# A change to a kernel

A Trainium2 kernel in raw Bass. Each change is traced through the code before it is run; then its result is given, and at the end why.

## The inputs

From the reference program:

~~~python
D_MODEL = 1024
BATCH = 1
SEQ = 2048
DEPTH = 1
CHUNK = 64
SSD_EXPAND = 2
SSD_INNER = SSD_EXPAND * D_MODEL
SSD_HEADDIM = 64
SSD_HEADS = SSD_INNER // SSD_HEADDIM
SSD_GROUPS = 4
SSD_STATE = 128
SSD_CONV = 4
SSD_CONV_DIM = SSD_INNER + 2 * SSD_GROUPS * SSD_STATE
DT_MIN = 0.001
DT_MAX = 0.1
SC_WIDTH = D_MODEL
SC_CONV = 3
N_BRANCHES = 2
_S0 = SSD_INNER
_S1 = _S0 + SSD_CONV_DIM
_S2 = _S1 + SSD_HEADS
_S3 = _S2 + SC_WIDTH
_S4 = _S3 + SC_WIDTH
_S5 = _S4 + SC_WIDTH
IN_DIM = _S5 + N_BRANCHES * D_MODEL
IN_SPLITS = (_S0, _S1, _S2, _S3, _S4, _S5)
N_EXPERTS = 32
TOP_K = 4
EXPERT_FF = D_MODEL
SWIGLU_LIMIT = 7.0
SWIGLU_ALPHA = 1.702
DN_ALPHA = (2.0 * DEPTH) ** 0.25
DN_BETA = (8.0 * DEPTH) ** -0.25
LN_EPS = 1e-5
RMS_EPS = 1e-5
N_ADA = 6
kernel_name = 'hybrid_ssd_shortconv_moe_deepnorm'
_drawn_inputs = setup_inputs
def setup_inputs(seed: int = 0) -> dict:
    key = jax.random.key(seed)
    ks = jax.random.split(key, 26)
    L, D = DEPTH, D_MODEL
    def nrm(k, shape, scale):
        return jax.random.normal(k, shape, jnp.float32) * scale
    dt0 = jnp.exp(jax.random.uniform(ks[7], (L, SSD_HEADS), jnp.float32,
                                     minval=math.log(DT_MIN), maxval=math.log(DT_MAX)))
    return {
        'x': nrm(ks[0], (BATCH, SEQ, D), 1.0),
        'c': nrm(ks[1], (BATCH, D), 1.0),
        'w_ada': nrm(ks[2], (L, D, N_ADA * D), D ** -0.5),
        'b_ada': nrm(ks[3], (L, N_ADA * D), 0.02),
        'w_in': nrm(ks[4], (L, D, IN_DIM), D ** -0.5),
        'conv_ssd_w': nrm(ks[5], (L, SSD_CONV, SSD_CONV_DIM), SSD_CONV ** -0.5),
        'conv_ssd_b': nrm(ks[6], (L, SSD_CONV_DIM), 0.02),
        'dt_bias': dt0 + jnp.log(-jnp.expm1(-dt0)),
        'a_log': jnp.log(jax.random.uniform(ks[8], (L, SSD_HEADS), jnp.float32, minval=1.0, maxval=16.0)),
        'd_skip': 1.0 + nrm(ks[9], (L, SSD_HEADS), 0.02),
        'ssd_norm_w': 1.0 + nrm(ks[10], (L, SSD_INNER), 0.02),
        'w_ssd_out': nrm(ks[11], (L, SSD_INNER, D), DN_BETA * SSD_INNER ** -0.5),
        'conv_short_w': nrm(ks[12], (L, SC_CONV, SC_WIDTH), SC_CONV ** -0.5),
        'w_short_out': nrm(ks[13], (L, SC_WIDTH, D), DN_BETA * SC_WIDTH ** -0.5),
        'b_gate': nrm(ks[14], (L, N_BRANCHES * D), 0.02),
        'w_o': nrm(ks[15], (L, D, D), DN_BETA * D ** -0.5),
        'ln1_g': 1.0 + nrm(ks[16], (L, D), 0.02),
        'ln1_b': nrm(ks[17], (L, D), 0.02),
        'w_router': nrm(ks[18], (L, D, N_EXPERTS), D ** -0.5),
        'b_router': nrm(ks[19], (L, N_EXPERTS), 0.01),
        'w_gu': nrm(ks[20], (L, N_EXPERTS, D, 2 * EXPERT_FF), D ** -0.5),
        'b_gu': nrm(ks[21], (L, N_EXPERTS, 2 * EXPERT_FF), 0.02),
        'w_down': nrm(ks[22], (L, N_EXPERTS, EXPERT_FF, D), DN_BETA * EXPERT_FF ** -0.5),
        'b_down': nrm(ks[23], (L, N_EXPERTS, D), 0.02),
        'ln2_g': 1.0 + nrm(ks[24], (L, D), 0.02),
        'ln2_b': nrm(ks[25], (L, D), 0.02),
    }
def setup_inputs(seed=0):
    import zlib
    import numpy as np
    out = dict(_drawn_inputs(seed))
    spreads = {}
    factors = {'conv_ssd_b': 8.0,
     'd_skip': 25.625,
     'ssd_norm_w': 24.592,
     'b_gate': 8.0,
     'b_router': 4.356,
     'b_gu': 8.0,
     'b_down': 8.0,
     'ln2_g': 8.285,
     'ln2_b': 8.033}
    for name, (base, spread) in spreads.items():
        noise = np.random.default_rng([zlib.crc32(name.encode()), seed]).standard_normal(out[name].shape)
        drawn = base * np.exp(spread * noise) if base else spread * noise
        out[name] = __import__('jax').numpy.asarray(drawn.astype(out[name].dtype))
    for name, factor in factors.items():
        out[name] = (out[name] * factor).astype(out[name].dtype)
    return out
~~~

## The kernel

This version passes the check below. Parts that the changes do not touch are left out, as marked.

~~~python
import math
from contextlib import ExitStack
import concourse.bass as bass
from concourse import mybir
F32 = mybir.dt.float32
F32R = mybir.dt.float32r
I32 = mybir.dt.int32
F16 = mybir.dt.float16
U32 = mybir.dt.uint32
ALU = mybir.AluOpType
ACT = mybir.ActivationFunctionType
AX = mybir.AxisListType
P = 128
D = 1024
SEQ = 2048
KD = D // P
TT = SEQ // P
INNER = 2 * D
HEADS = 32
HD = 64
# ... lines 21 to 25 left out
EXPERTS = 32
TOPK = 4
# ... lines 28 to 33 left out
BANK = 512
# ... lines 35 to 42 left out
ROW_Q = ROW_Z + N_Z
ROW_GATE = ROW_Q + N_SC
N_ROWS = ROW_GATE + N_GATE
MOE_TILES = SEQ * TOPK // P + EXPERTS
# ... lines 47 to 55 left out
def wait(eng, sem, value):
    if isinstance(value, int) and value <= 0:
        return
    eng.wait_ge(sem, value)
def apart(eng, S):
    eng.sem_inc(S.passed, 1)
# ... lines 62 to 85 left out
        self.eng, self.sem, self.n, self.k = eng, sem, 0, 0
# ... lines 87 to 94 left out
def stack(ctx, nc, phase):
    def sb(name, shape, dt=F32):
        return ctx.enter_context(nc.sbuf_tensor(f"{phase}_{name}", shape, dt))
    def ps(name, shape, dt=F32):
        return ctx.enter_context(nc.psum_tensor(f"{phase}_ps_{name}", shape, dt))
# ... lines 100 to 106 left out
class Rows:
    GROUP = 4
# ... lines 109 to 111 left out
    PARTS = 2 * KD
    def __init__(self, ctx, nc, S, sem):
        sb, ps = stack(ctx, nc, "mod")
        self.bias = [sb(f"bias{g}", [P, BANK]) for g in range(2)]
        self.heads = S.heads
        self.dt_hi, self.dt_lo = (sb(f"dt_{n}", [P, KD, HEADS], F32R) for n in ("hi", "lo"))
        self.psR = ps("row", [P, BANK])
# ... lines 119 to 133 left out
def steps_of(pe, M, h_hi, h_lo, cols, ks=range(KD)):
# ... lines 135 to 140 left out
def project_bank(pe, S, w_hi, w_lo, h_hi, h_lo, b, ks=range(KD)):
    cols = slice(b * BANK, (b + 1) * BANK)
# ... lines 143 to 146 left out
def front(nc, A, S, sem, sems, M, h_hi, h_lo):
    with ExitStack() as ctx:
        sb, ps = stack(ctx, nc, "nin")
        R = 4
        GROUP = 4
# ... lines 152 to 155 left out
        PARTS = M.PARTS
# ... lines 157 to 169 left out
        KH = KD // 2
# ... lines 171 to 177 left out
        halves, stats, sqrt_done, inverse, normed, transposed, modulated, rounded, split = (
            sem(f"nin_{n}") for n in ("halves", "stats", "sqrt", "inverse", "normed", "transposed", "modulated", "rounded", "split"))
# ... lines 180 to 267 left out
                def turn(t):
                    pe.wait_ge(normed, t + 1)
                    for half in range(2):
                        wait(pe, modulated, 2 * t + half - 1)
                        for k in range(KH):
                            m = half * KH + k
                            last = pe.transpose(psT[half][:, k, :], xt[t % R][:, m * P:(m + 1) * P], S.ident[:])
                        last.then_inc(transposed, 1)
# ... lines 276 to 403 left out
        sb, ps = stack(ctx, nc, "dec")
# ... lines 405 to 497 left out
        sb, _ = stack(ctx, nc, "prj")
        TB = SEQ // BANK
# ... lines 500 to 520 left out
        S.yo, S.late = S.kept("y", [P, 2, BANK]), S.kept("late", [P, 3, BANK])
# ... lines 522 to 524 left out
        sb, ps = stack(ctx, nc, "prj")
        TB = SEQ // BANK
# ... lines 527 to 533 left out
        stored = sems("prj_stored", 2)
# ... lines 535 to 711 left out
def scan_tiles(nc, A, S, sem, sems, h_hi, h_lo, w_hi, w_lo, gb, w_split, done, load_w, round_w, split_w):
    with ExitStack() as ctx:
        sb, ps = stack(ctx, nc, "ssd")
        GT = HG * HD // P
        UNITS = GROUPS * TT
        TB = SEQ // BANK
        BANKS = N_LATE * TB
        STEPS = 3 * KD
# ... lines 720 to 1011 left out
def branches(nc, A, S, sem, sems):
    with ExitStack() as ctx:
        sb, ps = stack(ctx, nc, "brn")
        KY, KQ = INNER // P, KD
        ITEMS = KY + KQ
        NU = D // P
        TB = SEQ // BANK
        NRAW, NSQ = 8, 4
        SECOND = 16
# ... lines 1021 to 1027 stand in the diff
        w = S.brn_w
        w_hi = [sb(f"w_hi{i}", [P, ITEMS, P], F32R) for i in range(2)]
# ... lines 1030 to 1042 stand in the diff
                "part_a", "part_b", "scaled", "combined", "gates_on"))
        def middle(eng, tb, fn):
            with eng.Fori(1, NU // 2 - 1) as r:
                for s in range(2):
                    fn(r * 2 + (tb * NU + s), r * 2 + s, s)
# ... lines 1048 to 1050 left out
        with nc.Block() as block:
            @block.sync
            def _(sp):
# ... lines 1054 to 1068 left out
                def load_items(tb, items):
                    for j in items:
                        i = tb * ITEMS + j
                        src = S.y_d[j * P:(j + 1) * P] if j < KY else S.rows_d[(ROW_Q + j - KY) * P:(ROW_Q + j - KY + 1) * P]
                        if i >= NRAW:
                            sp.wait_ge(low, i - NRAW + 1)
                            if (i - NRAW) % ITEMS < KY:
                                squares = (i - NRAW) // ITEMS * KY + (i - NRAW) % ITEMS + 1
# ... lines 1077 to 1079 left out
                for tb in range(TB):
# ... lines 1081 to 1095 left out
                    if tb + 1 < TB:
                        load_items(tb + 1, range(NRAW))
                    load(tb * NU + NU - 1, NU - 1, 1, tb)
                sp.wait_ge(low, TB * ITEMS)
                apart(sp, S)
                sp.wait_ge(squared, TB * KY)
# ... lines 1102 to 1120 stand in the diff
                    middle(pool, tb, lambda u, n, s: store(u, n, s, tb))
# ... lines 1122 to 1127 stand in the diff
                    wait(act, unit_done, u - 1)
                    for c in range(W3):
                        act.wait_ge(w_in[c], 16 * u + 16)
                        act.copy(w_hi[s][:, c * KD:(c + 1) * KD, :], w[c][:]).then_inc(w_rounded, 1)
# ... lines 1132 to 1145 stand in the diff
                            round_w(tb * NU + 1, 1, 1)
                        if j < KY:
                            act.activation(hi[:, j, :], raw[j % NRAW], ACT.Identity, scale=nw[:, j:j + 1]).then_inc(rounded, 1)
                            wait(act, summed, tb * KY + j - NSQ + 1)
                            act.activation(sq[j % NSQ], raw[j % NRAW], ACT.Square).then_inc(squared, 1)
# ... lines 1151 to 1155 left out
                    wait(act, combined, tb * NU)
                    act.activation(rstd, psQ[:], ACT.Sqrt, bias=S.eps[:], scale=1.0 / INNER).then_inc(root_done, 1)
                    for s in range(2):
                        open_gates(tb * NU + s, s, s)
                    middle(act, tb, weights_and_gates)
# ... lines 1161 to 1169 stand in the diff
                    for c in range(W3):
                        part = slice(c * KD, (c + 1) * KD)
                        dve.wait_ge(w_rounded, W3 * u + c + 1)
                        dve.tensor_tensor(w_lo[s][:, part, :], w[c][:], w_hi[s][:, part, :].bitcast(F32), ALU.subtract).then_inc(w_split, 1)
# ... lines 1174 to 1180 stand in the diff
                    dve.tensor_tensor(ta[s][:], ta[s][:], gates[s][:, 0, :], ALU.mult).then_inc(scaled, 1)
# ... lines 1182 to 1187 stand in the diff
                    if j == 0:
                        wait(dve, ss_done, tb)
                        dve.tensor_copy(sqs[:], sq[0]).then_inc(summed, 1)
                    else:
                        dve.wait_ge(summed, i)
                        dve.tensor_tensor(sqs[:], sqs[:], sq[j % NSQ], ALU.add).then_inc(summed, 1)
                def items(tb, js):
                    for j in js:
                        dve.wait_ge(rounded, tb * ITEMS + j + 1)
                        if j < KY:
                            dve.scalar_tensor_tensor(out=lo[:, j, :], in0=raw[j % NRAW], scalar=nw[:, j:j + 1],
                                                     in1=hi[:, j, :].bitcast(F32), op0=ALU.mult, op1=ALU.subtract).then_inc(low, 1)
                        else:
                            dve.tensor_tensor(lo[:, j, :], raw[j % NRAW], hi[:, j, :].bitcast(F32), ALU.subtract).then_inc(low, 1)
                        if 0 < j <= KY:
                            add_square(tb, j - 1)
# ... lines 1204 to 1213 stand in the diff
                    dve.wait_ge(rstd_ready, tb + 1)
                    with dve.Fori(0, NU // 2 - 1) as r:
# ... lines 1216 to 1223 stand in the diff
                    wait(pe, combined, u - 1)
                    for k in range(ITEMS):
# ... lines 1226 to 1249 left out
def mix_out(nc, A, S, sem, sems):
    with ExitStack() as ctx:
        sb, ps = stack(ctx, nc, "mix")
# ... lines 1253 to 1256 left out
        g1, sh2, sc2 = sb("g1", [P, D]), sb("sh2", [P, D]), sb("sc2", [P, D])
        wo = S.wo
# ... lines 1259 to 1265 stand in the diff
            return [sb(f"{name}{i}", shape, dt) for i in range(R)]
        wr = sb("w_router", [P, KD, EXPERTS])
        br = sb("b_router", [P, EXPERTS])
# ... lines 1269 to 1271 left out
        hT = [wo[i][:].rearrange("p (k t) -> p k t", k=KD) for i in range(2)]
# ... lines 1273 to 1280 stand in the diff
        past = [sb(f"past{i}", [P, EXPERTS], F16) for i in range(C)]
        ranks = sb("ranks", [P, TOPK, EXPERTS])
        par_in, wo_rounded, wo_split = (sem(f"mix_{n}") for n in ("params", "wo_rounded", "wo_split"))
# ... lines 1284 to 1295 stand in the diff
            def _(sp):
                def load_wo(k):
# ... lines 1298 to 1307 stand in the diff
                    sp.dma_start(xt[t % R][:], A["x"][t * P:(t + 1) * P, :]).then_inc(x_in[t % R], 16)
# ... lines 1309 to 1312 left out
                sp.dma_start(wr[:], A["w_router_t"].rearrange("p (k n) -> p k n", k=KD)).then_inc(par_in, 16)
                for dst, name in ((lg, "ln1_g"), (lb, "ln1_b"), (br, "b_router")):
                    sp.dma_start(dst[:], A[name][0].partition_broadcast(P)).then_inc(par_in, 16)
                for dst, i in ((sc2, ADA_SC2), (sh2, ADA_SH2)):
# ... lines 1317 to 1332 stand in the diff
                pool.wait_ge(made, 3)
                pool.affine_select(out=strict[:], in_=ones[:], pattern=[[1, P]], compare_op=ALU.is_gt, fill=0.0,
                                   base=0, channel_multiplier=-1).then_inc(made, 1)
                def store(t):
                    s = t % R
                    pool.wait_ge(x1_ready, t + 1)
                    apart(pool, S)
                    pool.dma_start(S.x1_d[t * P:(t + 1) * P, :], x1[s][:]).then_inc(x1_out[s], 16)
                    pool.wait_ge(h_ready, t + 1)
# ... lines 1342 to 1378 stand in the diff
            @block.tensor
            def _(pe):
# ... lines 1381 to 1401 stand in the diff
                    for half in range(2):
                        wait(pe, h_kept, 2 * (t - 1) + half + 1)
                        for k in range(KH):
# ... lines 1405 to 1452 stand in the diff
                        dve.wait_ge(par_in, 112)
                    dve.wait_ge(x_in[s], 16 * (t // R + 1))
                    parts = 1 if t < TT - 1 else 2
                    for part in range(parts):
                        cols = slice(part * D // parts, (part + 1) * D // parts)
                        dve.wait_ge(mixed, 2 * t + part + 3 - parts)
# ... lines 1459 to 1462 left out
                def first_moments(t):
                    s = t % R
                    for half in range(2):
                        dve.wait_ge(summed, t + 1 + (half if t == TT - 1 else 0))
                        dve.bn_stats(st[s][:, half, :], r[:, half * BANK:(half + 1) * BANK]).then_inc(halves, 1)
                def first_centre(t):
                    s = t % R
                    dve.wait_ge(halves, 2 * (t + 1))
                    apart(dve, S)
                    dve.bn_aggr(mv[s][:], st[s][:]).then_inc(stats, 1)
                    dve.wait_ge(stats, t + 1)
                    dve.scalar_tensor_tensor(out=r[:], in0=r[:], scalar=mv[s][:, 0:1], in1=lg[:], op0=ALU.subtract,
                                             op1=ALU.mult).then_inc(centred1, 1)
                def first_scale(t):
                    s = t % R
                    dve.wait_ge(root1, t + 1)
                    dve.reciprocal(rs[s][:], sd[s][:]).then_inc(inv1, 1)
                    dve.wait_ge(inv1, t + 1)
                    dve.wait_ge(centred1, t + 1)
                    wait(dve, x1_out[s], 16 * (t // R))
                    dve.scalar_tensor_tensor(out=x1[s][:], in0=r[:], scalar=rs[s][:], in1=lb[:], op0=ALU.mult,
                                             op1=ALU.add).then_inc(x1_ready, 1)
                def second_moments(t):
                    s = t % R
                    dve.wait_ge(x1_ready, t + 1)
                    for half in range(2):
                        dve.bn_stats(st2[s][:, half, :], x1[s][:, half * BANK:(half + 1) * BANK]).then_inc(halves2, 1)
                def second_centre(t):
                    s = t % R
                    dve.wait_ge(halves2, 2 * (t + 1))
                    apart(dve, S)
                    dve.bn_aggr(mv2[s][:], st2[s][:]).then_inc(stats2, 1)
                    dve.wait_ge(stats2, t + 1)
                    wait(dve, h_out[s], 16 * (t // R))
                    wait(dve, turned, 2 * (t - R + 1))
                    dve.scalar_tensor_tensor(out=xn[s][:], in0=x1[s][:], scalar=mv2[s][:, 0:1], in1=sc2[:], op0=ALU.subtract,
                                             op1=ALU.mult).then_inc(centred2, 1)
                def second_scale(t):
                    s = t % R
                    dve.wait_ge(root2, t + 1)
                    dve.reciprocal(rs2[s][:], sd2[s][:]).then_inc(inv2, 1)
                    dve.wait_ge(inv2, t + 1)
                    dve.wait_ge(centred2, t + 1)
                    dve.scalar_tensor_tensor(out=xn[s][:], in0=xn[s][:], scalar=rs2[s][:], in1=sh2[:], op0=ALU.mult,
                                             op1=ALU.add).then_inc(h_ready, 1)
# ... lines 1508 to 1516 left out
                def which_f(t):
                    dve.wait_ge(choice, CHOICE * t + 2)
                    dve.tensor_copy(idxf[:], idx[:, 0:TOPK]).then_inc(choice, 1)
                def flags(t):
                    if t == 0:
                        dve.wait_ge(made, 4)
                    dve.wait_ge(choice, CHOICE * t + 3)
                    dve.tensor_tensor(S.hot[:, t, :, :], idxf[:].unsqueeze(2).to_broadcast([P, TOPK, EXPERTS]),
                                      iota_e[:].unsqueeze(1).to_broadcast([P, TOPK, EXPERTS]), ALU.is_equal).then_inc(choice, 1)
                def choose(t):
                    dve.wait_ge(choice, CHOICE * t + 4)
                    with nc.allow_low_precision("counts up to 4"):
                        dve.tensor_reduce(S.chosen[:, t, :], S.hot[:, t, :, :].rearrange("p k e -> p e k"), AX.X, ALU.add).then_inc(choice, 1)
                def add_past(t):
                    dve.wait_ge(choice, CHOICE * t + 5)
                    wait(dve, ranked, t - C + 2)
                    dve.tensor_tensor(past[(t + 1) % C][:], past[t % C][:], S.chosen[:, t, :], ALU.add).then_inc(choice, 1)
                def weigh(t):
# ... lines 1535 to 1587 stand in the diff
    with ExitStack() as ctx:
        sb, ps = stack(ctx, nc, "rt")
        E = EXPERTS
# ... lines 1591 to 1752 left out
        sb, ps = stack(ctx, nc, "moe")
# ... lines 1754 to 1768 left out
        rows = sb("rows", [P, D])
        tok_i = sb("tok_i", [P, 1], I32)
        psG = ps("gu", [P, F2])
# ... lines 1772 to 1776 left out
        x_in, stored, homed = sem("moe_x"), sem("moe_stored"), sem("moe_homed")
# ... lines 1778 to 2057 left out
def combine(nc, A, S, sem, sems, out):
    with ExitStack() as ctx:
        sb, ps = stack(ctx, nc, "fin")
        R = 6
        Y = 4
        B = 4
# ... lines 2064 to 2079 left out
        g2_in, ln_in, bdn_in, alpha_ready, bdn_gated, copied, bdn_high, bdn_ready, turned, dense_high, dense_ready, taken, gated, added, \
            halves, stats, root, inverse, normed, ready = (sem(f"fin_{n}") for n in (
                "g2", "ln", "b_dn", "alpha", "b_dn_gated", "copied", "b_dn_high", "b_dn_ready", "turned", "dense_high", "dense_ready",
                "taken", "gated", "added", "halves", "stats", "root", "inverse", "normed", "ready"))
        row_in, stored = sems("fin_rows", R), sems("fin_stored", Y)
        with nc.Block() as block:
# ... lines 2086 to 2107 left out
            def _(pe):
# ... lines 2109 to 2113 left out
                for t in range(TT):
# ... lines 2115 to 2118 left out
                    for c in range(D // BANK):
                        cols = slice(c * BANK, (c + 1) * BANK)
                        pe.matmul(psB[t % B][:, cols], alpha[:], S.rows_of(t)[:, cols], start=True, stop=False)
                    pe.wait_ge(gated, t + 1)
                    for c in range(D // BANK):
                        cols = slice(c * BANK, (c + 1) * BANK)
# ... lines 2125 to 2129 left out
                    for c in range(D // BANK):
                        cols = slice(c * BANK, (c + 1) * BANK)
# ... lines 2132 to 2197 left out
def build(nc, A, out):
    with ExitStack() as top:
        in_use = []
        def sem(name):
            in_use.append(nc.alloc_semaphore(name=name))
            return in_use[-1]
# ... lines 2204 to 2207 left out
        def sems(name, n):
            return [sem(f"{name}{i}") for i in range(n)]
        def dram(name, shape, dt=F32):
            return nc.dram_tensor(name, shape, dt).ap()
        S = Shared()
        S.passed = nc.alloc_semaphore(name="passed")
        S.ada_d = dram("ada_scratch", (1, 4 * D))
# ... lines 2215 to 2221 stand in the diff
        S.sum_d = dram("sum_scratch", (SEQ + P, D))
        S.dense_d = dram("dense_scratch", (SEQ * EXPERTS, 1))
        sb, _ = stack(top, nc, "keep")
        S.ident = sb("ident", [P, P])
        S.tri = sb("tri", [P, P])
        S.ones = sb("ones", [P, P])
        S.eps = sb("eps", [P, 1])
        S.bank_stores, S.y_stores = N_LATE * SEQ // BANK // 3, GROUPS * TT // 2
        S.y_out, S.bank_out, S.brn_w_in = ([nc.alloc_semaphore(name=f"{name}{i}") for i in range(n)]
                                           for name, n in (("y_out", 2), ("bank_out", 3), ("brn_w", 3)))
# ... lines 2232 to 2235 left out
        S.prj_w = kept("w0", [P, KD, P])
        S.brn_w, S.w0 = [S.prj_w], []
# ... lines 2238 to 2240 left out
        S.w_hi0, S.w_lo0 = S.w0
        with ExitStack() as ctx:
# ... lines 2243 to 2249 left out
            with ExitStack() as hctx:
                sb, _ = stack(hctx, nc, "h")
                h_hi = sb("hi", [P, KD, SEQ], F32R)
                h_lo = sb("lo", [P, KD, SEQ], F32R)
# ... lines 2254 to 2257 left out
                _, ps = stack(first_psum, nc, "prj")
# ... lines 2259 to 2271 left out
        sb, _ = stack(top, nc, "keep")
        S.probs = sb("probs", [P, TT * TOPK])
        S.logits = sb("logits", [P, TT * EXPERTS])
        S.dense = S.logits
        S.slot_token = sb("slot_token", [P, MOE_COLS], I32)
        S.slot_home = sb("slot_home", [P, MOE_COLS], I32)
        S.slot_prob = sb("slot_prob", [P, MOE_COLS], I32)
        S.expert = sb("expert", [P, MOE_COLS], I32)
        S.fresh = sb("fresh", [P, MOE_COLS], I32)
# ... lines 2281 to 2290 stand in the diff
            def routed(name, shape, dt=F32):
                return routing.enter_context(nc.sbuf_tensor(f"route_{name}", shape, dt, side="right"))
            S.hot, S.chosen = routed("hot", [P, TT, TOPK, EXPERTS], F16), routed("chosen", [P, TT, EXPERTS], F16)
            S.top, S.rank, S.count = routed("top", [P, TT, 8]), routed("rank", [P, TT * TOPK]), routed("count", [P, EXPERTS])
            mix_out(nc, A, S, sem, sems)
        S.spent = in_use[:]
        in_use.clear()
        sb, _ = stack(top, nc, "keep")
        S.w_gu = [sb(f"w_gu{c}", [P, D * 2 * FF // GU_ROWS]) for c in range(GU_ROWS // P)]
        S.gu_in, S.x1_in = sems("gu_in", len(S.w_gu)), sems("x1_in", len(S.w_gu))
        S.dense_out = sem("dense_out")
        S.rows_of = lambda t: S.w_gu[t // 4][:, t % 4 * D:(t % 4 + 1) * D]
# ... lines 2303 to 2308 left out
def layouts(i):
# ... lines 2310 to 2319 left out
    def col_tiles(w, width=P):
        rows, n = w.shape
# ... lines 2322 to 2368 left out
~~~

## The check

Each version is built for the chip and then run in the instruction-level simulator with its race detector on. The run must end, and the outputs must be finite and agree with the reference within bounds. A version can fail by a data race, a semaphore race, a deadlock, NaN or inf, wrong values, a read of memory that it has not written, or a refusal by the build. The simulator fills memory that was never written with NaN and refuses most reads of bytes that still belong to an earlier tile. The race detector takes semaphore waits and drains, with what follows from them, as order. Queue order serves between TensorE's matmuls and transposes, except in the row-tile case below; on another engine it does not order a compute instruction's write after an earlier compute instruction's read, whatever the distance. It also counts as data races, when nothing orders them, two engines on one PSUM bank and 32-partition quadrant, reads included; two matmuls from different row tiles of one tiling mode into one bank and quadrant; and two Pool instructions in which different Q7 cores both read or both write the same 16 partitions, the cores being counted from each operand's start partition. A wait on an engine's compute instruction covers its earlier compute instructions. Most reads of SBUF or PSUM bytes last written under another tensor's name are refused, padding included.

## Change 1, to the kernel above

~~~diff
--- before.py
+++ after.py
@@ -1021,7 +1021,7 @@
         raw = [S.wo[i // 2][:, i % 2 * BANK:(i % 2 + 1) * BANK] for i in range(NRAW)]
         hi = sb("hi", [P, ITEMS, BANK], F32R)
         lo = sb("lo", [P, ITEMS, BANK], F32R)
-        sq = [S.m[i // 2][:, i % 2 * BANK // P:(i % 2 + 1) * BANK // P, :].rearrange("p k t -> p (k t)") for i in range(NSQ)]
+        sq = [S.squares[i // 2][:, i % 2 * BANK // P:(i % 2 + 1) * BANK // P, :].rearrange("p k t -> p (k t)") for i in range(NSQ)]
         sqs = sb("sq_sum", [P, BANK])
         rstd = S.late[:, 2, :]
         W3 = ITEMS // KD
@@ -1030,13 +1030,13 @@
         w_lo = [sb(f"w_lo{i}", [P, ITEMS, P], F32R) for i in range(2)]
         gates = [S.yo, S.late[:, 0:2, :]]
         ta, stored = S.ta, S.mixin_out
-        tb_ = [sb(f"tb{i}", [P, BANK]) for i in range(2)]
+        tb_ = S.tb
         nw = sb("norm_w", [P, KY])
         psA = [ps(f"a{i}", [P, BANK]) for i in range(2)]
         psB = [ps(f"b{i}", [P, BANK]) for i in range(2)]
         psQ = ps("squares", [P, BANK])
         raw_in, w_in, gates_in = sems("brn_raw", NRAW), S.brn_w_in, sems("brn_gates", 2)
-        squared = sem("brn_squared")
+        squared, out_rounded, out_split = sem("brn_squared"), sem("brn_out_rounded"), sem("brn_out_split")
         nw_in, rounded, low, summed, w_rounded, w_split, item_used, unit_done, ss_done, root_done, rstd_ready, part_a, \
             part_b, scaled, combined, gates_on = (sem(f"brn_{n}") for n in (
                 "nw", "rounded", "low", "summed", "w_rounded", "w_split", "item_used", "unit", "ss", "root", "rstd",
@@ -1102,19 +1102,13 @@
                 apart(sp, S)
                 for k, dst in enumerate(S.wo):
                     sp.dma_start(dst[:], A["w_o"][k * P:(k + 1) * P, :]).then_inc(S.wo_in[k], 16)
-                sp.wait_ge(summed, TB * KY)
-                apart(sp, S)
-                for s in range(2):
-                    sp.wait_ge(stored[s], 16 * NU // 2)
-                    apart(sp, S)
-                for t, dst in enumerate(S.m):
-                    sp.dma_start(dst[:], S.mixin_d[:, t * P:(t + 1) * P].rearrange("(k p) t -> p k t", p=P)).then_inc(S.m_in[t], 16)
             @block.gpsimd
             def _(pool):
                 def store(u, n, s, tb):
-                    pool.wait_ge(combined, u + 1)
+                    pool.wait_ge(out_split, u + 1)
                     apart(pool, S)
-                    pool.dma_start(S.mixin_d[bass.ds(n * P, P), tb * BANK:(tb + 1) * BANK], ta[s][:]).then_inc(stored[s], 16)
+                    for part, src in zip(S.mixin_d, (tb_[s], ta[s])):
+                        pool.dma_start(part[bass.ds(n * P, P), tb * BANK:(tb + 1) * BANK], src[:]).then_inc(stored[s], 16)
                 for tb in range(TB):
                     for s in range(2):
                         store(tb * NU + s, s, s, tb)
@@ -1122,6 +1116,13 @@
                     if tb + 1 < TB:
                         store(tb * NU + NU - 2, NU - 2, 0, tb)
                         store(tb * NU + NU - 1, NU - 1, 1, tb)
+                pool.wait_ge(summed, TB * KY)
+                apart(pool, S)
+                for s in range(2):
+                    pool.wait_ge(stored[s], 32 * NU // 2)
+                    apart(pool, S)
+                for dst, part in zip(S.m, S.mixin_d):
+                    pool.dma_start(dst[:], part[:, 0:P].rearrange("(k p) t -> p k t", p=P).bitcast(F32R)).then_inc(S.m_in[0], 16)
             @block.scalar
             def _(act):
                 def round_w(u, n, s):
@@ -1132,14 +1133,22 @@
                 def open_gates(u, n, s):
                     act.wait_ge(gates_in[s], 16 * (u - s) + 32)
                     act.activation(gates[s][:], gates[s][:], ACT.Sigmoid).then_inc(gates_on, 1)
+                def round_out(u, s):
+                    act.wait_ge(combined, u + 1)
+                    act.copy(tb_[s][:].bitcast(F32R), ta[s][:]).then_inc(out_rounded, 1)
                 def weights_and_gates(u, n, s):
                     round_w(u, n, s)
                     open_gates(u, n, s)
+                    round_out(u - 2, s)
                 act.wait_ge(nw_in, 16)
                 for tb in range(TB):
                     round_w(tb * NU, 0, 0)
+                    if tb:
+                        round_out(tb * NU - 2, 0)
                     for j in range(ITEMS):
                         i = tb * ITEMS + j
+                        if tb and j == SECOND + 4:
+                            round_out(tb * NU - 1, 1)
                         act.wait_ge(raw_in[j % NRAW], 16 * (i // NRAW + 1))
                         wait(act, item_used, (tb - 1) * ITEMS + j + 1 if tb else 0)
                         if j == ITEMS - 4:
@@ -1161,9 +1170,11 @@
                     ends(tb, weights_and_gates)
                 for s in range(2):
                     u, n = TB * NU - 2 + s, NU - 2 + s
-                    act.wait_ge(combined, u + 1)
+                    round_out(u, s)
+                    act.wait_ge(out_split, u + 1)
                     apart(act, S)
-                    act.dma_start(S.mixin_d[n * P:(n + 1) * P, (TB - 1) * BANK:TB * BANK], ta[s][:]).then_inc(S.last_out, 16)
+                    for part, src in zip(S.mixin_d, (tb_[s], ta[s])):
+                        act.dma_start(part[n * P:(n + 1) * P, (TB - 1) * BANK:TB * BANK], src[:]).then_inc(S.last_out, 16)
             @block.vector
             def _(dve):
                 def split_w(u, n, s):
@@ -1174,7 +1185,7 @@
                 def combine(u, n, s):
                     dve.wait_ge(unit_done, u + 1)
                     dve.wait_ge(gates_on, u + 1)
-                    wait(dve, stored[s], 8 * (u - s))
+                    wait(dve, stored[s], 16 * (u - s))
                     dve.tensor_tensor(ta[s][:], psA[s][:], rstd, ALU.mult).then_inc(part_a, 1)
                     dve.tensor_tensor(tb_[s][:], psB[s][:], gates[s][:, 1, :], ALU.mult).then_inc(part_b, 1)
                     dve.wait_ge(part_a, u + 1)
@@ -1182,6 +1193,9 @@
                     dve.wait_ge(part_b, u + 1)
                     dve.wait_ge(scaled, u + 1)
                     dve.tensor_tensor(ta[s][:], ta[s][:], tb_[s][:], ALU.add).then_inc(combined, 1)
+                def split_out(u, s):
+                    dve.wait_ge(out_rounded, u + 1)
+                    dve.tensor_tensor(ta[s][:].bitcast(F32R), ta[s][:], tb_[s][:], ALU.subtract).then_inc(out_split, 1)
                 def add_square(tb, j):
                     i = tb * KY + j
                     dve.wait_ge(squared, i + 1)
@@ -1204,10 +1218,14 @@
                 dve.wait_ge(nw_in, 16)
                 for tb in range(TB):
                     split_w(tb * NU, 0, 0)
+                    if tb:
+                        split_out(tb * NU - 2, 0)
                     items(tb, range(SECOND))
                     if tb:
                         combine(tb * NU - 1, NU - 1, 1)
                     items(tb, range(SECOND, ITEMS))
+                    if tb:
+                        split_out(tb * NU - 1, 1)
                     split_w(tb * NU + 1, 1, 1)
                     dve.wait_ge(root_done, tb + 1)
                     dve.reciprocal(rstd, rstd).then_inc(rstd_ready, 1)
@@ -1216,8 +1234,11 @@
                         for s in range(2):
                             combine(r * 2 + (tb * NU + s), r * 2 + s, s)
                             split_w(r * 2 + (tb * NU + s + 2), r * 2 + s + 2, s)
+                            split_out(r * 2 + (tb * NU + s), s)
                     combine(tb * NU + NU - 2, NU - 2, 0)
+                split_out(TB * NU - 2, 0)
                 combine(TB * NU - 1, NU - 1, 1)
+                split_out(TB * NU - 1, 1)
             @block.tensor
             def _(pe):
                 def unit(u, n, s, first=None, last=False):
@@ -1259,7 +1280,11 @@
         NWO = len(wo)
         def pair(name, shape, dt=F32):
             return [sb(f"{name}{i}", shape, dt) for i in range(2)]
-        mt, mt_hi, mt_lo = S.m, pair("m_hi", [P, KD, P], F32R), pair("m_lo", [P, KD, P], F32R)
+        NM = 3
+        mt_hi, mt_lo = ([S.m[n]] + [sb(f"m_{name}{i}", [P, KD, P], F32R) for i in range(1, NM)] for n, name in enumerate(("hi", "lo")))
+        hp = pair("partial", [P, P])
+        GROUPED = P // EXPERTS
+        pick = sb("pick", [P, EXPERTS])
         R = 4
         C = 4
         def ring(name, shape, dt=F32):
@@ -1273,8 +1298,8 @@
         psM = [ps(f"m{i}", [P, D]) for i in range(2)]
         KH = KD // 2
         psT = [ps(f"t{i}", [P, KH, P]) for i in range(2)]
-        psL = ps("logits", [P, BANK])
-        psR = ps("rank", [P, TT * EXPERTS])
+        psG, psL = ps("grouped", [P, BANK]), ps("logits", [P, BANK])
+        counts = psG[:, P:P + EXPERTS]
         iota_e = sb("iota_e", [P, EXPERTS])
         idx, idxf = sb("idx", [P, 8], U32), sb("idxf", [P, TOPK])
         strict, ones = sb("strict", [P, P], F16), sb("ones", [P, P], F16)
@@ -1284,12 +1309,12 @@
         wo_in, t_in = S.wo_in, S.m_in
         x1_out, h_out = sems("mix_x1_out", R), sems("mix_h_out", R)
         x_in = sems("mix_x_in", R)
-        made, choice, ranked, weighed, rank_kept, counted = (sem(f"mix_{n}") for n in (
-            "made", "choice", "ranked", "weighed", "rank_kept", "counted"))
+        made, choice, ranked, weighed, rank_kept, counted, grouped, partial, picks = (sem(f"mix_{n}") for n in (
+            "made", "choice", "ranked", "weighed", "rank_kept", "counted", "grouped", "partial", "picks"))
         CHOICE = 6
-        m_rounded, m_split, mixed, gated, summed, halves, stats, root1, inv1, centred1, x1_ready, halves2, stats2, \
+        mixed, gated, summed, halves, stats, root1, inv1, centred1, x1_ready, halves2, stats2, \
             root2, inv2, centred2, h_ready, turned, h_kept, routed, logits = (sem(f"mix_{n}") for n in (
-                "m_rounded", "m_split", "mixed", "gated", "summed", "halves", "stats", "root1", "inv1", "centred1",
+                "mixed", "gated", "summed", "halves", "stats", "root1", "inv1", "centred1",
                 "x1", "halves2", "stats2", "root2", "inv2", "centred2", "h", "turned", "h_kept", "routed", "logits"))
         with nc.Block() as block:
             @block.sync
@@ -1298,10 +1323,6 @@
                     wait(sp, wo_split, k - NWO + 1)
                     apart(sp, S)
                     sp.dma_start(wo[k % NWO][:], A["w_o"][k * P:(k + 1) * P, :]).then_inc(wo_in[k % NWO], 16)
-                def load_m(t):
-                    wait(sp, m_split, t - 1)
-                    apart(sp, S)
-                    sp.dma_start(mt[t % 2][:], S.mixin_d[:, t * P:(t + 1) * P].rearrange("(k p) t -> p k t", p=P)).then_inc(t_in[t % 2], 16)
                 def load_x(t):
                     wait(sp, summed, t - R + 1)
                     apart(sp, S)
@@ -1317,16 +1338,23 @@
                     sp.dma_start(dst[:], S.ada_d[0, i * D:(i + 1) * D].partition_broadcast(P)).then_inc(par_in, 16)
                 load_x(1)
                 for t in range(2, TT):
-                    if t == TT - BANK // P:
-                        for part in S.mixin_out:
-                            sp.wait_ge(part, 16 * (D // P * SEQ // BANK // 2 - 1))
-                            apart(sp, S)
-                        sp.wait_ge(S.last_out, 32)
-                        apart(sp, S)
-                    load_m(t)
                     load_x(t)
             @block.gpsimd
             def _(pool):
+                def load_m(t):
+                    if t == TT - BANK // P:
+                        for part in S.mixin_out:
+                            pool.wait_ge(part, 32 * (D // P * SEQ // BANK // 2 - 1))
+                            apart(pool, S)
+                        pool.wait_ge(S.last_out, 64)
+                        apart(pool, S)
+                    wait(pool, mixed, 2 * (t - NM + 1))
+                    apart(pool, S)
+                    for dst, part in zip((mt_hi, mt_lo), S.mixin_d):
+                        pool.dma_start(dst[t % NM][:], part[:, t * P:(t + 1) * P].rearrange("(k p) t -> p k t", p=P).bitcast(F32R)).then_inc(
+                            t_in[t % NM], 16)
+                for t in range(1, NM):
+                    load_m(t)
                 pool.iota(iota_e[:], [[1, EXPERTS]], base=0, channel_multiplier=0, allow_small_or_imprecise_dtypes=True).then_inc(made, 1)
                 pool.memset(ones[:], 1.0).then_inc(made, 1)
                 pool.memset(past[0][:], 0.0).then_inc(made, 1)
@@ -1342,37 +1370,38 @@
                     apart(pool, S)
                     pool.dma_start(S.h2_d[t * P:(t + 1) * P, :], xn[s][:]).then_inc(h_out[s], 16)
                 for t in range(TT):
+                    if t + NM < TT:
+                        load_m(t + NM)
                     store(t)
                 for s in range(R):
                     pool.wait_ge(x1_out[s], 16 * TT // R)
                     pool.wait_ge(h_out[s], 16 * TT // R)
             @block.scalar
             def _(act):
-                def round_m(t):
-                    act.wait_ge(t_in[t % 2], 16 * (t // 2 + 1))
-                    wait(act, mixed, 2 * (t - 1))
-                    act.copy(mt_hi[t % 2][:], mt[t % 2][:]).then_inc(m_rounded, 1)
                 def first_root(t):
                     act.wait_ge(stats, t + 1)
                     act.activation(sd[t % R][:], mv[t % R][:, 1:2], ACT.Sqrt, bias=S.eps[:]).then_inc(root1, 1)
                 def second_root(t):
                     act.wait_ge(stats2, t + 1)
                     act.activation(sd2[t % R][:], mv2[t % R][:, 1:2], ACT.Sqrt, bias=S.eps[:]).then_inc(root2, 1)
+                def keep_partial(t):
+                    act.wait_ge(grouped, t + 1)
+                    wait(act, routed, t - 1)
+                    act.copy(hp[t % 2][:], psG[:, 0:P]).then_inc(partial, 1)
                 def keep_h(t):
-                    wait(act, routed, t - 1)
+                    wait(act, grouped, t - 1)
                     for half in range(2):
                         act.wait_ge(turned, 2 * t + half + 1)
                         act.copy(hT[t % 2][:, half * KH:(half + 1) * KH, :], psT[half][:]).then_inc(h_kept, 1)
-                round_m(0)
                 for k in range(KD):
                     act.wait_ge(wo_in[k % NWO], 16 * (k // NWO + 1))
                     act.copy(wo_hi[:, k, :], wo[k % NWO][:]).then_inc(wo_rounded, 1)
-                for t in range(TT + 2):
-                    if t + 1 < TT:
-                        round_m(t + 1)
+                for t in range(TT + 3):
+                    if t >= 3:
+                        keep_partial(t - 3)
                     if 1 <= t <= TT:
                         first_root(t - 1)
-                    if t >= 2:
+                    if 2 <= t < TT + 2:
                         keep_h(t - 2)
                     if 1 <= t <= TT:
                         second_root(t - 1)
@@ -1381,21 +1410,21 @@
                 def mix_step(t, half, k):
                     s, cols = t % 2, slice(half * BANK, (half + 1) * BANK)
                     for n, (x, w) in enumerate(((mt_hi, wo_hi), (mt_hi, wo_lo), (mt_lo, wo_hi))):
-                        last = pe.matmul(psM[s][:, cols], x[s][:, k, :], w[:, k, cols], start=(k == 0 and n == 0),
+                        last = pe.matmul(psM[s][:, cols], x[t % NM][:, k, :], w[:, k, cols], start=(k == 0 and n == 0),
                                          stop=(k == KD - 1 and n == 2))
                     if k == KD - 1:
                         last.then_inc(mixed, 1)
                 def first_mix():
-                    pe.wait_ge(m_split, 1)
+                    pe.wait_ge(t_in[0], 32)
                     for k in range(KD):
                         pe.wait_ge(wo_split, k + 1)
                         for half in range(2):
                             mix_step(0, half, k)
-                def mix(t, half):
-                    if half == 0:
-                        pe.wait_ge(m_split, t + 1)
+                def mix(t, half, ks=range(KD)):
+                    if half == 0 and ks.start == 0:
+                        pe.wait_ge(t_in[t % NM], 32 * (t // NM + 1))
                         wait(pe, gated, t - 1)
-                    for k in range(KD):
+                    for k in ks:
                         mix_step(t, half, k)
                 def turn(t):
                     pe.wait_ge(h_ready, t + 1)
@@ -1405,48 +1434,60 @@
                             m = half * KH + k
                             last = pe.transpose(psT[half][:, k, :], xn[t % R][:, m * P:(m + 1) * P], S.ident[:])
                         last.then_inc(turned, 1)
-                def route(t):
+                def group(t):
                     if t == 0:
                         pe.wait_ge(par_in, 112)
-                    wait(pe, logits, t)
+                    wait(pe, partial, t)
                     for k in range(KD):
                         if k % KH == 0:
                             pe.wait_ge(h_kept, 2 * t + k // KH + 1)
-                        last = pe.matmul(psL[:, 0:EXPERTS], hT[t % 2][:, k, :], wr[:, k, :], start=(k == 0), stop=(k == KD - 1))
-                    last.then_inc(routed, 1)
+                        j = k % GROUPED
+                        last = pe.matmul(psG[j * EXPERTS:(j + 1) * EXPERTS, 0:P], wr[:, k, :], hT[t % 2][:, k, :],
+                                         start=k < GROUPED, stop=k >= KD - GROUPED)
+                    last.then_inc(grouped, 1)
+                def route(t):
+                    if t == 0:
+                        pe.wait_ge(picks, GROUPED)
+                    pe.wait_ge(partial, t + 1)
+                    wait(pe, logits, t)
+                    wait(pe, weighed, t)
+                    pe.matmul(psL[:, 0:EXPERTS], hp[t % 2][:], pick[:], start=True, stop=True).then_inc(routed, 1)
                 def rank(q):
-                    cols = slice(q * EXPERTS, (q + 1) * EXPERTS)
+                    cols = slice((q % 2 + 1) * EXPERTS, (q % 2 + 2) * EXPERTS)
                     if q == 0:
                         pe.wait_ge(made, 4)
                     pe.wait_ge(choice, CHOICE * q + 5)
                     wait(pe, weighed, q)
-                    pe.matmul(psR[:, cols], strict[:], S.chosen[:, q, :], start=True, stop=False)
-                    pe.matmul(psR[:, cols], ones[:], past[q % C][:], start=False, stop=True).then_inc(ranked, 1)
+                    wait(pe, logits, q + 1)
+                    pe.matmul(psL[:, cols], strict[:], S.chosen[:, q, :], start=True, stop=False)
+                    pe.matmul(psL[:, cols], ones[:], past[q % C][:], start=False, stop=True).then_inc(ranked, 1)
                 def count():
-                    pe.wait_ge(logits, TT)
-                    pe.matmul(psL[:, EXPERTS:2 * EXPERTS], ones[:], past[(TT - 1) % C][:], start=True, stop=False)
+                    pe.wait_ge(partial, TT)
+                    pe.matmul(counts, ones[:], past[(TT - 1) % C][:], start=True, stop=False)
                     pe.wait_ge(choice, CHOICE * (TT - 1) + 5)
-                    pe.matmul(psL[:, EXPERTS:2 * EXPERTS], ones[:], S.chosen[:, TT - 1, :], start=False, stop=True).then_inc(counted, 1)
+                    pe.matmul(counts, ones[:], S.chosen[:, TT - 1, :], start=False, stop=True).then_inc(counted, 1)
                 first_mix()
                 for t in range(1, TT + 2):
                     if t < TT:
-                        mix(t, 0)
-                    if t >= 2:
-                        turn(t - 2)
+                        mix(t, 0, range(0, KH))
                     if t >= 4:
                         rank(t - 4)
                     if t < TT:
+                        mix(t, 0, range(KH, KD))
+                    if t >= 2:
+                        turn(t - 2)
+                    if t >= 3:
+                        route(t - 3)
+                    if t < TT:
                         mix(t, 1)
                     if t >= 2:
-                        route(t - 2)
+                        group(t - 2)
                 rank(TT - 2)
+                route(TT - 1)
                 count()
                 rank(TT - 1)
             @block.vector
             def _(dve):
-                def split_m(t):
-                    dve.wait_ge(m_rounded, t + 1)
-                    dve.tensor_tensor(mt_lo[t % 2][:], mt[t % 2][:], mt_hi[t % 2][:].bitcast(F32), ALU.subtract).then_inc(m_split, 1)
                 def residual(t):
                     s = t % R
                     if t == 0:
@@ -1535,53 +1576,51 @@
                     dve.wait_ge(ranked, t + 1)
                     dve.wait_ge(choice, CHOICE * t + 4)
                     wait(dve, rank_kept, t)
-                    dve.tensor_tensor(ranks[:], S.hot[:, t, :, :], psR[:, t * EXPERTS:(t + 1) * EXPERTS].unsqueeze(1).to_broadcast(
+                    dve.tensor_tensor(ranks[:], S.hot[:, t, :, :], psL[:, (t % 2 + 1) * EXPERTS:(t % 2 + 2) * EXPERTS].unsqueeze(1).to_broadcast(
                         [P, TOPK, EXPERTS]), ALU.mult).then_inc(weighed, 1)
                 def keep_rank(t):
                     dve.wait_ge(weighed, t + 1)
                     dve.tensor_reduce(S.rank[:, t * TOPK:(t + 1) * TOPK], ranks[:], AX.X, ALU.add).then_inc(rank_kept, 1)
-                split_m(0)
                 for k in range(KD):
                     dve.wait_ge(wo_rounded, k + 1)
                     dve.tensor_tensor(wo_lo[:, k, :], wo[k % NWO][:], wo_hi[:, k, :].bitcast(F32), ALU.subtract).then_inc(wo_split, 1)
+                for j in range(GROUPED):
+                    rows = slice(j * EXPERTS, (j + 1) * EXPERTS)
+                    dve.tensor_copy(pick[rows, :], S.ident[rows, rows]).then_inc(picks, 1)
                 for t in range(TT + 4):
                     normed, routes, ranks_of = 1 <= t <= TT, 3 <= t < TT + 3, 4 <= t < TT + 4
                     if normed:
                         residual(t - 1)
-                    if t + 1 < TT:
-                        split_m(t + 1)
+                    if t == TT + 3:
+                        dve.wait_ge(counted, 1)
+                        dve.tensor_copy(S.count[:], counts).then_inc(counted, 1)
+                    if ranks_of:
+                        weigh(t - 4)
+                    if normed:
+                        first_moments(t - 1)
+                    if ranks_of:
+                        keep_rank(t - 4)
+                    if normed:
+                        first_centre(t - 1)
+                        first_scale(t - 1)
                     if routes:
                         keep_logits(t - 3)
                     if normed:
-                        first_moments(t - 1)
+                        second_moments(t - 1)
                     if routes:
                         best(t - 3)
-                    if normed:
-                        first_centre(t - 1)
-                    if routes:
                         which(t - 3)
-                    if normed:
-                        first_scale(t - 1)
-                    if routes:
-                        which_f(t - 3)
-                    if normed:
-                        second_moments(t - 1)
-                    if routes:
-                        flags(t - 3)
                     if normed:
                         second_centre(t - 1)
                     if routes:
-                        choose(t - 3)
+                        which_f(t - 3)
+                        flags(t - 3)
                     if normed:
                         second_scale(t - 1)
+                    if routes:
+                        choose(t - 3)
                     if routes and t < TT + 2:
                         add_past(t - 3)
-                    if t == TT + 3:
-                        dve.wait_ge(counted, 1)
-                        dve.tensor_copy(S.count[:], psL[:, EXPERTS:2 * EXPERTS]).then_inc(counted, 1)
-                    if ranks_of:
-                        weigh(t - 4)
-                        keep_rank(t - 4)
                 dve.wait_ge(rank_kept, TT)
                 dve.wait_ge(counted, 2)
 def route(nc, A, S, sem, sems):
@@ -2215,7 +2254,7 @@
         S.rows_d = dram("rows_scratch", (N_ROWS * P, SEQ))
         S.sums_d = dram("sums_scratch", (1, TT * HEADS * P))
         S.y_d = dram("y_scratch", (INNER, SEQ))
-        S.mixin_d = dram("mixin_scratch", (D, SEQ))
+        S.mixin_d = [dram(f"mixin_{n}_scratch", (D, SEQ)) for n in ("hi", "lo")]
         S.x1_d = dram("x1_scratch", (SEQ, D))
         S.h2_d = dram("h2_scratch", (SEQ, D))
         S.b_gu_d = dram("b_gu_scratch", (EXPERTS, 2 * FF))
@@ -2281,10 +2320,15 @@
         S.tiles = sb("tiles", [P, 3], I32)
         with ExitStack() as mctx:
             sb, _ = stack(mctx, nc, "mix")
-            S.wo, S.m = [sb(f"wo{i}", [P, D]) for i in range(4)], [sb(f"m{i}", [P, KD, P]) for i in range(2)]
-            S.ta, S.mixin_out = [sb(f"out{i}", [P, BANK]) for i in range(2)], sems("brn_stored", 2)
+            S.wo, S.m = [sb(f"wo{i}", [P, D]) for i in range(4)], []
+            for n in ("hi", "lo"):
+                at = nc.sbuf_base
+                S.m.append((sb(f"sq_{n}", [P, KD, P]), nc.alloc_sbuf_tensor_at(f"mix_m_{n}0", [P, KD, P], F32R, offset=at)))
+            S.squares, S.m = zip(*S.m)
+            S.ta, S.tb, S.mixin_out = [sb(f"out{i}", [P, BANK]) for i in range(2)], [sb(f"out_hi{i}", [P, BANK]) for i in range(2)], sems(
+                "brn_stored", 2)
             S.last_out = sem("brn_last_stored")
-            S.wo_in, S.m_in = sems("mix_wo", 4), sems("mix_in", 2)
+            S.wo_in, S.m_in = sems("mix_wo", 4), sems("mix_in", 3)
             in_use.extend(S.y_out + S.bank_out + S.brn_w_in)
             branches(nc, A, S, sem, sems)
             across.close()
~~~

### Trace

1. The diff, in order.
 - `sq` views `S.squares`, and `tb_` becomes the kept `S.tb`. New semaphores are `out_rounded` and `out_split`.
 - The m prefetch leaves sp for the Pool queue. Stores now write two DRAM parts, 32 per unit on `stored[s]`.
 - ACT gains `round_out`, DVE gains `split_out`, and the stored wait becomes `16 * (u - s)`.
 - Mix: `mt_hi`/`mt_lo` become three-slot rings loaded as F32R. `hp`, `pick` and bank `psG` are added, and `psR` goes.
 - Router: `group` (four column tiles), `keep_partial`, then `route`. Ranks move to `psL[:, 32:96]` and counts to `psG[:, 128:160]`.
 - The PE, ACT and DVE loops are reordered.
 - Build: `mixin_d` doubles, an aliased `mix_m_*0` is placed at `nc.sbuf_base`, and `m_in` has 3 semaphores.

2. Is each output unit rounded once and in order? ACT's middle loop covers n=2..5, calling `round_out(u - 2, s)` for n=0..3. The body of `ends` is left out; its two units, 6 and 7, would give 4 and 5. The next tb gives 6 at its start and 7 at j=20, and the tail gives 30 and 31. DVE runs `split_out` for 0..5 in its loop, then 6, then 7. The orders match.

3. Can ACT and DVE block each other? For unit u, DVE runs `combine(u-2)`, `split_w(u)`, `split_out(u-2)`. ACT runs `round_w(u)`, `open_gates(u)`, `round_out(u-2)`. `split_w` needs `round_w`, which comes before the wait on `combined`. At a tb boundary with u=8, ACT's j=20 waits `combined >= 8`. DVE reaches `combine(7)` after items 0..15, which need only ACT items 0..15. Items 16..23 come after that combine, so no cycle forms.

4. Hazards on `ta` and `tb_`. ACT overwrites `tb_` after `combined`, so DVE's read of it is done. DVE overwrites `ta` after `out_rounded`, so ACT's read is done. The stores wait `out_split >= u+1`. `combine(u)` waits `16*(u-s)`: at u=8, s=0 that is 128, four stores of 32 (units 0, 2, 4, 6). At u=30 it is 480, fifteen stores. Each pair lands before the next pair on that semaphore can be issued, so no later increment can stand in.

5. The first m load. Pool waits `summed >= 64`, which covers DVE's last square read, then `stored[s] >= 32*8//2 = 128`, all of tb 0 (mt 0 needs columns 0..127). The DMA writes `mix_m_hi0` and `mix_m_lo0` under the names PE reads. The squares tensor at the same bytes is no longer read. Taking `at` before `sb` gives both the same offset if `nc.sbuf_base` is the allocation point, which the printed lines do not contradict.

6. Is the F32R DMA legal? The Trainium skill's DMA page says an F32R destination always counts as a cast, and that a casting DMA must be issued from GpSimd. Every such load is on Pool. ACT's last stores go from F32 tiles to F32 DRAM, so no cast falls on HWDGE. The hi part was written by ACT as F32R and the lo part by DVE as F32R.

7. The ring. `load_m(3)` waits `mixed >= 2`, both halves of mix 0. PE waits `32 * (t // NM + 1)`: t=0, 32; t=3, 64; t=15, 192. The two DMAs of one slot share a semaphore, but PE waits for the full 32, and the next pair is issued only after that tile was used. `load_m(12)` waits 480 on each `stored` and 64 on `last_out` (2 units × 2 parts × 16). Tiles 4..11 need tb 1 and 2, which landed before `combine(30)` and `combine(31)` in the previous phase.

8. PSUM size: psM takes 4 banks, psT 2, psG 1, psL 1, which is 8. In `group`, k=0..3 start and k=4..7 finish in quadrants k%4. The skill's PSUM page makes a zero region one bank by the written quadrants, so each start clears only its own 32 partitions. All K are 128, so there is one row tile. Start partitions 0, 32, 64 and 96 are legal.

9. Value of the regrouped logits. `hp[32j+e, token]` holds the partial sum over k=j and k=j+4. `pick[32j+e, e]` is 1, from `S.ident[rows, rows]`, and each copy stays in one quadrant. `hp` as stationary against `pick` sums the four partials per token. PE waits `picks >= 4` first.

10. psG conflicts. `group(t)` waits `partial >= t`, and `keep_partial(t)` waits `grouped >= t+1`. `hp[t%2]` is rewritten after `routed >= t-1`. `hT[t%2]` is rewritten after `grouped >= t-1`. `count` waits `partial >= 16`, so ACT's last read is over. DVE reads counts after `counted`.

11. psL conflicts, middle trip t=8. `rank(4)` waits `logits >= 5` and `weighed >= 4`, so both DVE reads before it are done. `weigh(4)` waits `ranked >= 5`. `route(5)` waits `weighed >= 5` and `logits >= 5`. `keep_logits(5)` is left out, but its count gates `rank(5)` through `logits >= 6`. PE writes and DVE reads alternate fully.

12. Does the new order deadlock? In trip 8 DVE's `residual(7)` needs mix 7, complete in PE trip 7. `weigh(4)` needs `rank(4)`, which needs choices made in DVE trip 7. `route(5)` needs `keep_partial(5)`, first in ACT trip 8, after `group(5)` of PE trip 7. `keep_logits(5)` follows. `group(6)` needs `keep_h(6)`, which needs `turn(6)` and DVE's `first_centre(7)`. Nothing points back.

13. The tail. PE runs `rank(14)`, `route(15)`, `count`, `rank(15)`. Question: `count` reads `past[3]` before its choice wait, and its old `logits >= 16` wait is gone; is `add_past(14)` ordered? `route(15)` waits `weighed >= 15`. `weigh(14)` is in DVE trip 18 and `add_past(14)` in trip 17, so that wait covers it. DVE trip 18 does `weigh(14)`, `keep_logits(15)`, `choose(15)`, and choice reaches 95. Trip 19 waits `counted`, then `ranked >= 16`. ACT's last trip, 18, has `keep_partial(15)`, with `group(15)` in PE trip 17. All end.

14. Reordered DVE work. `best`, `which`, `which_f`, `flags`, `choose` and `add_past` keep their choice counts 1..6. `past[(t+1)%4]` is overwritten after `ranked >= t-2`, past the read by `rank(t-3)`. `ranks` is guarded by `rank_kept`.

15. Space. Branches is unchanged, since `tb_` only moves. In mix the m tiles stay at 24 KiB, and the growth is 4 KiB (`out_hi`), 1 KiB (`hp`) and 128 bytes. The visible large tensors come to under 200 KiB against about 208, though the full total cannot be formed.

16. The riskiest access is `count` reading `past[3]` early, closed by `wait(pe, weighed, t)` in `route(15)`. Next is the aliased `mix_m_*0` load, closed by `pool.wait_ge(summed, TB * KY)`. What is left is the unseen space total and the allocation at `sbuf_base`. The forecast is a pass.

Verdict before the run: it passes the check (chance of passing: 82 in 100).

### Result

The version passed the check. It also gave the right result on a Trainium2 chip.

## Why change 1 passed

A near version failed with a data race:

~~~text
RaceCondition: Single-core race (core 0)
WRITE(mix_xn1) without proper synchronization with prior op READ(brn_tb0) that updates brn_last_stored to 16, but this WRITE only waited on brn_last_stored >= 0 since its last clear or decrement (80 increments before that are not counted). The prior op is SDMA packets on HWDGE queue of Activation (qActDynamicHW) engines 0,1,2,3,4,5,6,7,8,9,10,11,12,13,14,15 (#164 on engine 0).
[cut]
~~~

From that version to this one (the hunks that bear on the fault; 7 others are left out):

~~~diff
--- before.py
+++ after.py
@@ -1031,5 +1031,5 @@
         gates = [S.yo, S.late[:, 0:2, :]]
         ta, stored = S.ta, S.mixin_out
-        tb_ = [sb(f"tb{i}", [P, BANK]) for i in range(2)]
+        tb_ = S.tb
         nw = sb("norm_w", [P, KY])
         psA = [ps(f"a{i}", [P, BANK]) for i in range(2)]
@@ -2326,5 +2326,6 @@
                 S.m.append((sb(f"sq_{n}", [P, KD, P]), nc.alloc_sbuf_tensor_at(f"mix_m_{n}0", [P, KD, P], F32R, offset=at)))
             S.squares, S.m = zip(*S.m)
-            S.ta, S.mixin_out = [sb(f"out{i}", [P, BANK]) for i in range(2)], sems("brn_stored", 2)
+            S.ta, S.tb, S.mixin_out = [sb(f"out{i}", [P, BANK]) for i in range(2)], [sb(f"out_hi{i}", [P, BANK]) for i in range(2)], sems(
+                "brn_stored", 2)
             S.last_out = sem("brn_last_stored")
             S.wo_in, S.m_in = sems("mix_wo", 4), sems("mix_in", 3)
~~~

The fragile place is the life of the new hi tiles. The last two units are stored by `act.dma_start(part[n * P:(n + 1) * P, (TB - 1) * BANK:TB * BANK], src[:]).then_inc(S.last_out, 16)` with `src` from `(tb_[s], ta[s])`. No printed line in `branches` waits for them. Pool waits `S.last_out, 64` only before `load_m(12)`, well into `mix_out`.

In the near version `tb_` was `sb(f"tb{i}", [P, BANK])` on the stack of `branches`. Its bytes were free when the phase ended, and `mix_xn1` took them. The message names that pair: a write of `mix_xn1` against the DMA read of `brn_tb0` that brings `brn_last_stored` to 16, which fits the first of the four stores, with no wait on the writer's side. The message supplies the rule: a compute write to reused bytes must be ordered after the DMA's completion.

Here `tb_ = S.tb`, allocated beside `S.ta` under `mctx`, outlives the phase, so no tile of `mix_out` gets those bytes. Earlier stores from a slot are covered by `wait(dve, stored[s], 16 * (u - s))`, 480 at the last pair.

The trace in hindsight. The forecast was right, but no step decided this risk. Step 4 proves reuse of `ta` and `tb_` inside the phase, and step 7 recounts `last_out` at 64. Neither asks who owns the `tb_` bytes while the last stores are in flight, and step 15 treats the move as space only. Steps 2 (`ends`), 11 (`keep_logits`), 15 (the total) and 5 (`nc.sbuf_base`) rested on left-out lines or a builder assumption. The pass settles that space, the aliased first m tiles and the tail order of `count` hold in this run. The near version on a chip: not run.

To carry over. When a change makes a phase's scratch tile the source of a DMA that is still in flight at the phase's end, check that the tile is allocated in a scope reaching the wait on that DMA's full count.
